# A change to a kernel

A Trainium2 kernel in raw Bass. Each change is traced through the code before it is run; then its result is given, and at the end why.

## The inputs

From the reference program:

~~~python
D_MODEL = 1024
BATCH = 1
SEQ = 512
DEPTH = 2
HEAD_DIM = 64
MOBA_HEADS = 8
SB_HEADS = 8
MOBA_WIDTH = MOBA_HEADS * HEAD_DIM
SB_WIDTH = SB_HEADS * HEAD_DIM
ATTN_IN = 3 * (MOBA_WIDTH + SB_WIDTH)
ATTN_OUT = MOBA_WIDTH + SB_WIDTH
MOBA_BLOCK = 256
MOBA_TOPK = 3
MOBA_Q_CHUNK = 32
SB_Q_BLOCK = 128
ROPE_THETA = 500000.0
ROPE_DIMS = HEAD_DIM // 4
GDN_HEADS = 8
GDN_HEAD_DIM = 128
GDN_WIDTH = GDN_HEADS * GDN_HEAD_DIM
GDN_IN = 4 * GDN_WIDTH + 2 * GDN_HEADS
GDN_CONV = 4
GDN_CHUNK = 64
FFN_HIDDEN = -(-8 * D_MODEL // (3 * 256)) * 256
N_EVEN = (DEPTH + 1) // 2
N_ODD = DEPTH // 2
EPS = 1e-6
GRID_W = 64
CTX_LEN = 256
N_GROUPS = 4
GROUP_W = D_MODEL // N_GROUPS
A_HEADS = GROUP_W // HEAD_DIM
A_KV_HEADS = A_HEADS // 2
A_WINDOW = 128
BLK = 128
CONV_CH = GROUP_W
CONV_K = 31
C_HEADS = GROUP_W // HEAD_DIM
C_QK_DIM = HEAD_DIM // 2
C_V_DIM = HEAD_DIM
D_HEADS = GROUP_W // HEAD_DIM
NA_KH = 8
NA_KW = 16
FFN_HIDDEN_2 = -(-8 * D_MODEL // (3 * 256)) * 256
def setup_inputs(seed=0):
    out = dict(first_inputs(seed))
    for name, value in second_inputs(seed + 1).items():
        if name != "x":
            out[name + "_2"] = value
    return out
def setup_inputs(seed=0):
    import zlib
    import numpy as np
    out = dict(_drawn_inputs(seed))
    spreads = {}
    factors = {'norm_mix_g': 2.925,
     'gdn_norm_g': 5.172,
     'attn_sink_2': 8.0,
     'conv_b_2': 8.0,
     'conv_ln_g_2': 3.568,
     'conv_ln_b_2': 21.39,
     'diff_lq1_2': 8.0,
     'diff_lk1_2': 8.0,
     'diff_lq2_2': 8.0,
     'diff_lk2_2': 8.0,
     'diff_subln_g_2': 4.237,
     'na_rpb_2': 44.154,
     'norm_ffn_g': 3.169}
    for name, (base, spread) in spreads.items():
        noise = np.random.default_rng([zlib.crc32(name.encode()), seed]).standard_normal(out[name].shape)
        drawn = base * np.exp(spread * noise) if base else spread * noise
        out[name] = jnp.asarray(drawn.astype(out[name].dtype))
    for name, factor in factors.items():
        out[name] = (out[name] * factor).astype(out[name].dtype)
    return out
~~~

## The kernel

This version passes the check below. Parts that the changes do not touch are left out, as marked.

~~~python
from contextlib import ExitStack
import numpy as np
import concourse.bass as bass
from concourse import mybir
F32 = mybir.dt.float32
F32R = mybir.dt.float32r
I32 = mybir.dt.int32
ALU = mybir.AluOpType
ACT = mybir.ActivationFunctionType
AX_X = mybir.AxisListType.X
P = 128
D = 1024
DC = D // P
T = 512
TC = 256
TA = T + TC
NT = T // P
F = 2816
FC = F // P
# ... lines 20 to 23 left out
SLOTS = 4
TILE = DC * 256
UP = FC // 2
# ... lines 27 to 55 left out
    for layer in range(4):
# ... lines 57 to 74 left out
def build_program(nc, w_tiles, d_tiles, xT, ctxT, positions, consts, params, rope_tables, bias_tables, outT):
    COUNT = {step[0]: step[2] for step in linear_plan()}
    G0, E0, at, read = {}, {}, 0, 8
# ... lines 78 to 80 left out
        G0[name], FROM[name] = at, FROM[again] if again else seen[kind]
# ... lines 82 to 86 left out
    with ctx:
        def sb(name, shape, dt=F32):
            return ctx.enter_context(nc.sbuf_tensor(name, shape, dt))
        def sem(name):
            return ctx.enter_context(nc.semaphore(name))
        with ExitStack() as rounded:
            RING_R = rounded.enter_context(nc.sbuf_tensor("RING_R", [P, SLOTS, TILE], F32R))
        ring = sb("ring", [P, SLOTS, TILE])
        X = sb("X", [P, DC, TA])
# ... lines 96 to 104 left out
        with ExitStack() as mixer:
            def part(name, shape, dt=F32):
                return mixer.enter_context(nc.sbuf_tensor(name, shape, dt))
# ... lines 108 to 114 left out
        with ExitStack() as ffn:
            def part(name, shape, dt=F32R):
                return ffn.enter_context(nc.sbuf_tensor(name, shape, dt))
            with ExitStack() as heads:
                O_HI = heads.enter_context(nc.sbuf_tensor("O_HI", [P, DC, TA], F32R))
                O_LO = heads.enter_context(nc.sbuf_tensor("O_LO", [P, DC, TA], F32R))
            with ExitStack() as hidden:
                HID_HI = hidden.enter_context(nc.sbuf_tensor("HID_HI", [P, UP, T], F32R))
                HID_LO = hidden.enter_context(nc.sbuf_tensor("HID_LO", [P, UP, T], F32R))
            with ExitStack() as side_in:
                side_in.enter_context(nc.sbuf_tensor("CTX_GAP", [P, 11 * TA], F32R))
                CTX_HI = side_in.enter_context(nc.sbuf_tensor("CTX_HI", [P, DC, TC], F32R))
                CTX_LO = side_in.enter_context(nc.sbuf_tensor("CTX_LO", [P, DC, TC], F32R))
            NORMED = part("NORMED", [P, DC, T], F32)
# ... lines 129 to 134 stand in the diff
            NORM_SUM = part("NORM_SUM", [P, TA], F32)
            NORM_SQ = part("NORM_SQ", [P, 2, TA], F32)
            part("GAP", [P, 3200 - 4 * TA])
            with ExitStack() as units:
                units.enter_context(nc.sbuf_tensor("UNIT_GAP", [P, 2 * TILE], F32R))
                U_HI = units.enter_context(nc.sbuf_tensor("U_HI", [P, 2, TILE // 2], F32R))
                U_LO = units.enter_context(nc.sbuf_tensor("U_LO", [P, 2, TILE // 2], F32R))
            W_HI, W_LO = part("W_HI", [P, 2, TILE]), part("W_LO", [P, 2, TILE])
            H_HI, H_LO = part("H_HI", [P, DC, T]), part("H_LO", [P, DC, T])
# ... lines 144 to 153 left out
        x_loaded = sem("x_loaded")
        ctx_loaded = sem("ctx_loaded")
        tile_loaded = [sem(f"tile_loaded{s}") for s in range(SLOTS)]
        tile_done = sem("tile_done")
# ... lines 158 to 166 left out
        def sig(name):
            if name not in scratch:
                scratch[name] = sem(name)
            return scratch[name]
# ... lines 171 to 177 left out
        def over_tiles(eng, n, body, chain=None):
# ... lines 179 to 194 left out
        def over_pairs(eng, n, first, second, chain=None, steps=0):
            base = chain.n if chain else 0
            with eng.Fori(0, n // 2) as i:
                if chain:
                    chain.n = i * (2 * steps) + base
                for v in range(2):
                    first(i * 2 + v, v, i)
                    second(i * 2 + v, v, i)
            if chain:
                chain.n = base + steps * n
# ... lines 205 to 223 left out
        def wait_tile(pe, name, u, i):
            g = G0[name] + u
            pe.wait_ge(tile_loaded[g % SLOTS], (i + g // SLOTS + 1) * 16)
            return g % SLOTS
        def pe_feature_tiles(pe, name, src, segs, n, first=0, chunks=2, nb=None, ready=None):
# ... lines 229 to 231 left out
            def body(t, u, i):
# ... lines 233 to 243 left out
                mm.then_inc(tile_done, 1)
            over_tiles(pe, n, body)
        def act_copy_tiles(act, name, dst, segs, n, first=0, chunks=2, nb=None, scale=1.0):
            g0 = G0[name] + first
# ... lines 248 to 250 left out
            def body(t, u, i):
                act.wait_ge(tile_done, t + (g0 + 1))
# ... lines 253 to 269 left out
        def act_token_tiles(act, name, dst, tokens, n, first, cols=256, nb=4, col0=0):
            g0 = G0[name] + first
# ... lines 272 to 280 left out
        SPLIT, _n = {}, 0
# ... lines 282 to 293 left out
        def side(name):
            return COUNT[name] > OWN[name]
        def parts_of(name):
            return DOWN if name.startswith("down") else TILE
        def round_tile(act, name, u, i, m, used=None):
# ... lines 299 to 307 left out
        def rest_tile(eng, name, u, i, m, used=None):
            g = G0[name] + u
            apart = 2 if side(name) else 1
            b = (SPLIT[name] + (u // apart if not isinstance(m, int) else m)) % 2
            eng.wait_ge(sig("tile_rounded"), m + (SPLIT[name] + PIECES))
            w = parts_of(name)
            eng.tensor_tensor(W_LO[:, b, 0:w], ring[:, g % SLOTS, 0:w], W_HI[:, b, 0:w].bitcast(F32),
                              ALU.subtract).then_inc(sig("tile_split"), 1)
        def opens(name):
            return name in NEXT.values() and name.startswith("up") and name.endswith("00")
        def over_own(eng, name, body, between=None, chain=None, steps=0, apart_first=False):
            pairs = side(name)
            n = OWN[name]
            per = 2 if pairs else SLOTS
            apart = SLOTS // per
            first = 1 if apart_first else 0
            def step(m, v, i):
                if pairs and between:
                    between(m, v * apart + 1, i)
                body(m, v * apart, i)
            for m in range(first):
                step(m, m, 0)
            rounds = (n - 1 - first) // per
            base = chain.n if chain else 0
            if rounds:
                with eng.Fori(0, rounds) as i:
                    if chain:
                        chain.n = i * (per * steps) + base
                    for v in range(first, first + per):
                        step(i * per + v, v, i)
            if chain:
                chain.n = base + per * steps * rounds
            for m in range(first + rounds * per, n):
                step(m, m, 0)
        def next_own(eng, name, split, m, u, i):
            if split is rest_tile and takes_rest(name) == "gpsimd" and eng is not nc.gpsimd:
                return
            n = OWN[name]
            if not isinstance(m, int) or m < n - 1:
                split(eng, name, u + (2 if side(name) else 1), i, m + 1)
            elif name in NEXT:
                split(eng, NEXT[name], 0, 0, 0, G0[name] + (2 if side(name) else 1) * (n - 2) + 1)
        def pe_three(pe, o, w, hi, lo, x_hi, x_lo, n, wait=None):
# ... lines 351 to 357 left out
        def pe_three_pair(pe, o, w, cols, hi, lo, x_hi, x_lo, n, wait=None, issued=None):
            for k in range(n):
                if wait:
                    wait(k)
                for j in range(2):
                    to = PS[:, o + j * 512:o + j * 512 + w]
                    mm = pe.matmul(to, hi[:, cols(k, j)], x_hi(k), start=k == 0, stop=False)
                    if issued:
                        issued(k, j, mm)
                    pe.matmul(to, hi[:, cols(k, j)], x_lo(k), start=False, stop=False)
                    mm = pe.matmul(to, lo[:, cols(k, j)], x_hi(k), start=False, stop=k == n - 1)
            return mm
        def tile_cols(k, j):
# ... lines 371 to 376 left out
        def pe_out(pe, name, segs):
# ... lines 378 to 384 left out
            for m in range(OWN[name]):
# ... lines 386 to 388 left out
                if m == 0:
                    (c0, w), later = segs[0], segs[1:]
                    for p0 in range(0, DC, side_by_side):
# ... lines 392 to 396 left out
                        for p in range(p0, p0 + side_by_side):
                            if p // 2 < PIECES - 1:
                                pe.wait_ge(sig("piece_split"), b_p + p // 2 + 1)
                            else:
                                pe.wait_ge(sig("tile_split"), SPLIT[name] + 1)
                            pe.wait_ge(sig("heads_split"), b + p + 1)
                            for j in range(2):
# ... lines 404 to 407 left out
                                if p == DC - 1 and not later:
                                    mm.then_inc(tile_done if j else sig("out_first_done"), 1)
                    if not later:
                        continue
                else:
                    pe.wait_ge(sig("tile_split"), SPLIT[name] + m + 1)
                for j in range(2):
# ... lines 415 to 417 left out
                    mm.then_inc(tile_done if j else sig("out_first_done"), 1)
# ... lines 419 to 422 left out
        def act_out(act, name, segs, chain):
# ... lines 424 to 428 left out
            for x in range(PIECES):
                round_piece(act, name, x, heads_order(name)[2 * x] // 2)
                for k in heads_order(name)[2 * x:2 * x + 2]:
# ... lines 432 to 435 left out
                    act.activation(O_HI[:, k, 0:width], H[:, k, 0:width], ACT.Copy).then_inc(sig("heads_rounded"), 1)
# ... lines 437 to 454 left out
        def round_piece(act, name, n, x):
            g, b = G0[name], SPLIT[name] % 2
            if n == 0:
                act.wait_ge(tile_loaded[g % SLOTS], (g // SLOTS + 1) * 16)
                act.wait_ge(tile_done, g)
            c = slice(x * TILE // PIECES, (x + 1) * TILE // PIECES)
            act.activation(W_HI[:, b, c], ring[:, g % SLOTS, c], ACT.Copy).then_inc(
                sig("tile_rounded") if n == PIECES - 1 else sig("piece_rounded"), 1)
        def rest_piece(pool, name, n, x):
            g, b = G0[name], SPLIT[name] % 2
            if n == PIECES - 1:
                pool.wait_ge(sig("tile_rounded"), SPLIT[name] + PIECES)
# ... lines 467 to 469 left out
            pool.tensor_tensor(W_LO[:, b, c], ring[:, g % SLOTS, c], W_HI[:, b, c].bitcast(F32), ALU.subtract).then_inc(
                sig("tile_split") if n == PIECES - 1 else sig("piece_split"), 1)
# ... lines 472 to 481 left out
        def dve_out(dve, name, gate, segs):
# ... lines 483 to 486 left out
            for p, k in enumerate(heads_order(name)):
# ... lines 488 to 490 left out
                dve.tensor_tensor(O_LO[:, k, 0:width], H[:, k, 0:width], O_HI[:, k, 0:width].bitcast(F32),
                                  ALU.subtract).then_inc(sig("heads_split"), 1)
            b = base("dve", "out_first_done", OWN[name])
            for m in range(OWN[name]):
                for j in range(2):
                    if j or len(segs) == 2:
                        dve.wait_ge(tile_done, G0[name] + m + 1)
# ... lines 498 to 504 left out
        def pe_up(pe, layer, name, w):
            e0 = E0[name]
            normed = wait_normed(pe) if name[-1] == "0" else None
            def product(m, u, i, beside=None):
                v = u // (2 if side(name) else 1)
                b = (SPLIT[name] + v) % 2
                pe.wait_ge(sig("tile_split"), m + (SPLIT[name] + 1))
                pe.wait_ge(evac_done, m + (e0 - 1))
                per = products_per_tile(layer + 1, half)
# ... lines 514 to 525 stand in the diff
                              ahead_of, issued).then_inc(tile_done, 2 if side(name) and isinstance(m, int) and m == UP - 1 else 1)
            half = int(name[-1])
            if side(name):
                if half == 0:
                    pe_rows(pe, layer + 1, name)
                product(0, 0, 0)
                with pe.Fori(0, (UP - 3) // 2) as i:
# ... lines 533 to 538 left out
        def act_up(act, name, w):
            g0, e0 = G0[name], E0[name]
            apart = 2 if side(name) else 1
            def body(m, u, i):
# ... lines 543 to 545 left out
                act.wait_ge(tile_done, i * SLOTS + (g0 + u + 1))
# ... lines 547 to 549 left out
                act.activation(HID_HI[:, bass.ds(m, 1), 0:w], HIDDEN[:, v:v + 1, 0:w], ACT.Copy).then_inc(sig("hidden_rounded"), 1)
            over_own(act, name, body, apart_first=opens(name))
        def dve_up(dve, layer, name, w, chain):
            apart = 2 if side(name) else 1
            b = base("dve", "gate_silu", UP)
# ... lines 555 to 561 stand in the diff
                dve.wait_ge(sig("hidden_rounded"), m + (b2 + 1))
# ... lines 563 to 573 stand in the diff
            def wait_hidden(k):
                if k in (0, UP - 1):
                    pe.wait_ge(sig("hidden_split"), b_h + (UP if k else UP - 1))
            def product(m, u, i):
                b, o = (SPLIT[name] + u) % 2, 1024 + (u % 2) * 512
                pe.wait_ge(sig("tile_split"), m + (SPLIT[name] + 1))
                pe.wait_ge(evac_done, m + (e0 - 1))
                col = lambda k: slice(k * P, (k + 1) * P)
                pe_three(pe, o, w, lambda k: W_HI[:, b, col(k)], lambda k: W_LO[:, b, col(k)],
# ... lines 583 to 602 left out
        def closing_columns(layer, name):
            return (T, TC) if name[-2] == "1" else (0, TA if layer == 1 else T)
# ... lines 605 to 611 stand in the diff
                over_own(pool, name, body, apart_first=opens(name))
        def act_round(act, name):
            over_own(act, name, lambda m, u, i: next_own(act, name, round_tile, m, u, i))
        def act_beside(act, layer, name, k):
            if name == "down201":
                act_split_chunk(act, NORMED_CTX, TC, MOD[:, layer % 2, 3 * DC:4 * DC, 1], k)
            elif name == "down211":
                act_split_chunk(act, NORMED_4, T, MOD[:, (layer + 1) % 2, 0:DC, 0], k, bufs=4)
        def dve_beside(dve, layer, name, k):
            if name == "down201":
                if k == 0:
                    dve.wait_ge(sig("norm_rstd"), RSTD_NO["up200"])
# ... lines 624 to 637 left out
        def act_down(act, layer, name, chain):
# ... lines 639 to 647 left out
            for m in range(DC + 1):
                if m < DC:
                    next_own(act, name, round_tile, m, m, 0)
                elif name == "down211":
                    first_in_halves(act, LAST)
                elif both:
                    round_in(act, 2, 0, done)
                if m:
                    act.wait_ge(evac_done, E0[name] + m)
                    if both:
                        act_both_square(act, m - 1)
# ... lines 659 to 665 stand in the diff
                return
            act_rstd(act, closing_bank(name), c0, width, chain)
            act_beside(act, layer, name, DC - 1)
        def pool_down(pool, layer, name):
# ... lines 670 to 673 left out
            for m in range(DC):
                if takes_rest(name) == "gpsimd":
                    next_own(pool, name, rest_tile, m, m, 0)
                if m >= 2:
                    pool_add(pool, m - 1, width)
        def dve_down(dve, layer, name, gate, c0, w, chain):
            g0 = G0[name]
            after = "after_" + name
            def body(m, u, i):
                next_own(dve, name, rest_tile, m, u, i)
                if after in G0 and isinstance(m, int) and m == DC - 2:
# ... lines 685 to 690 stand in the diff
                                         scalar=gate[:, bass.ds(m, 1)], in1=X[:, bass.ds(m, 1), c0:c0 + w],
                                         op0=ALU.mult, op1=ALU.add).then_inc(evac_done, 1)
            if not closes(name):
                over_own(dve, name, body)
                return
            for m in range(DC):
                if name == "down101" and m >= 2:
                    dve_both_add(dve, m - 1)
                body(m, m, 0)
# ... lines 700 to 705 stand in the diff
        def act_square(act, k, c0, w):
            b = base("act", "norm_added", DC - 2) if k == 0 else BASE["act", "norm_added"] - (DC - 2)
# ... lines 708 to 711 left out
            act.activation(to, X[:, k, c0:c0 + w], ACT.Square).then_inc(sig("norm_squared"), 1)
# ... lines 713 to 747 left out
        def act_both_square(act, k):
# ... lines 749 to 751 left out
            act.activation(to, X[:, k, 0:T], ACT.Square, scale=BOTH_SCALE[:, k:k + 1]).then_inc(sig("both_squared"), 1)
# ... lines 753 to 783 left out
        def act_split_chunk(act, normed, w, shift, k, hi=H_HI, bufs=DC):
            act.wait_ge(sig("split_norm_scaled"), base("act", "split_norm_scaled", 1) + 1)
            act.activation(hi[:, k, 0:w], normed[:, k % bufs, 0:w], ACT.Identity, bias=shift[:, k:k + 1]).then_inc(
                sig("split_norm_rounded"), 1)
        def round_second(act, name, n):
            apart = 2 if side(name) else 1
            g, b = G0[name] + apart, (SPLIT[name] + 1) % 2
            if n == 0:
                act.wait_ge(tile_loaded[g % SLOTS], (g // SLOTS + 1) * 16)
                act.wait_ge(tile_done, G0[name])
            c = slice(n * TILE // 4, (n + 1) * TILE // 4)
# ... lines 795 to 804 stand in the diff
            dve_scaled_chunk(dve, NORMED, 0, T, gain, 0, rstd=rstd)
            dve_scaled_chunk(dve, NORMED, 0, T, gain, 1, rstd=rstd)
            for k in range(DC):
                if name == "attn_in" and k in FIRST_PIECES:
                    rest_first_piece(dve, FIRST_PIECES.index(k))
# ... lines 810 to 815 stand in the diff
        def round_first_piece(act, n):
            g, c = G0["attn_in"], piece_cols(n)
            if n == 0:
                act.wait_ge(tile_loaded[g % SLOTS], (g // SLOTS + 1) * 16)
            act.activation(W_HI[:, 0, c], ring[:, g % SLOTS, c], ACT.Copy).then_inc(sig("tile_rounded"), 1)
        def rest_first_piece(dve, n):
            g, c = G0["attn_in"], piece_cols(n)
            dve.wait_ge(sig("tile_rounded"), n + 1)
            ins = dve.tensor_tensor(W_LO[:, 0, c], ring[:, g % SLOTS, c], W_HI[:, 0, c].bitcast(F32), ALU.subtract)
            if n == PIECES - 1:
                ins.then_inc(sig("tile_split"), 1)
        def dve_scaled_chunk(dve, normed, c0, w, gain, k, bufs=DC, rstd=None):
# ... lines 828 to 830 left out
        def dve_rest_chunk(dve, normed, w, shift, k, hi=H_HI, lo=H_LO, bufs=DC):
# ... lines 832 to 834 left out
            dve.scalar_tensor_tensor(out=lo[:, k, 0:w], in0=normed[:, k % bufs, 0:w], scalar=shift[:, k:k + 1],
                                     in1=hi[:, k, 0:w].bitcast(F32), op0=ALU.add,
                                     op1=ALU.subtract).then_inc(sig("chunk_normed"), 1)
        def vectors(layer, first=True):
# ... lines 839 to 858 left out
        def dve_row_tile(dve, layer, name, n, u, i):
            g = G0[name] + u
            dve.wait_ge(sig("rows_spread"), 2 * layer if layer else 1)
            dve.wait_ge(tile_loaded[g % SLOTS], (i + g // SLOTS + 1) * 16)
            vs = len(vectors(layer, name[-1] == "0"))
            for v in range(vs):
                for j in range(2):
                    d = base("dve", "row_product", 1)
                    if d >= 2:
                        dve.wait_ge(sig("row_product"), d - 1)
                    ins = dve.tensor_tensor_reduce(out=ROW_DUMPS[d % 2], in0=ring[:, g % SLOTS, j * 1024:(j + 1) * 1024], in1=ROWS[v if layer else 1],
                                                   scale=1.0, scalar=0.0, op0=ALU.mult, op1=ALU.add,
                                                   accum_out=MOD[:, layer % 2, n * 2 + j:n * 2 + j + 1, v])
                    ins.then_inc(sig("row_product"), 1)
        def pe_ada0(pe):
# ... lines 874 to 877 left out
            pe.drain().then_inc(tile_done, ADA_START)
# ... lines 879 to 895 left out
        def pe_attn_in(pe):
            e0 = E0["attn_in"]
            normed = wait_normed(pe)
            def start(m, v):
                if not isinstance(m, int) or m:
                    pe.wait_ge(sig("tile_split"), m + (SPLIT["attn_in"] + 1))
                pe.wait_ge(evac_done, m + (e0 - 1))
                return W_HI[:, (SPLIT["attn_in"] + v) % 2, :], W_LO[:, (SPLIT["attn_in"] + v) % 2, :]
            def features(m, v):
                hi, lo = start(m, v)
                pe_three_pair(pe, v * 1024, T, tile_cols, hi, lo, lambda k: H_HI[:, k, :], lambda k: H_LO[:, k, :],
                              DC, normed if isinstance(m, int) and m == 0 else None).then_inc(tile_done, 2)
# ... lines 908 to 912 left out
            for m in range(8, 12):
                hi, lo = start(m, m % 2)
                for a in range(NT):
                    tok, col = slice(a * P, (a + 1) * P), lambda k: slice(k * 256, (k + 1) * 256)
                    mm = pe_three(pe, (m % 2) * 1024 + a * 256, 256, lambda k: H_HI[:, k, tok], lambda k: H_LO[:, k, tok],
                                  lambda k: hi[:, col(k)], lambda k: lo[:, col(k)], DC)
                mm.then_inc(tile_done, 3)
        def act_sines(act, chain):
# ... lines 921 to 923 left out
            act.activation(SIN1, SIN1, ACT.Copy, scale=const("sign")).then_inc(sig("angles_done"), 1)
# ... lines 925 to 937 stand in the diff
                    act.wait_ge(ctx_loaded, 16)
                if m == 9:
                    act.wait_ge(evac_done, E0["attn_in"] + 8)
                    act.activation(QK1[:, 8:12, :], QK1[:, 8:12, :], ACT.Copy, scale=0.125)
                if m == 11:
                    act_sines(act, chain)
                act.wait_ge(tile_done, g0 + attn_at(m) + 1)
                act.activation(V1[:, :, (m - 8) * 256:(m - 7) * 256],
                               PS[:, (m % 2) * 1024:(m % 2 + 1) * 1024].rearrange("p (a c) -> p a c", a=NT),
                               ACT.Copy).then_inc(evac_done, 1)
        def dve_attn_in(dve, chain):
            for m in range(8):
                dve_row_tile(dve, 0, "attn_in", m + ADA_START, 2 * m + 1, 0)
            for m in range(8, 12):
                for n, u in attn_ada(m):
                    dve_row_tile(dve, 0, "attn_in", n, u, 0)
                if m == 8:
                    dve_angles(dve, chain, COS1, 0.25)
                if m == 9:
# ... lines 957 to 963 stand in the diff
            dve.wait_ge(sig("row_product"), b)
# ... lines 965 to 972 left out
        def dve_ada_end(dve, layer, name, chain, tiles=ADA):
# ... lines 974 to 1578 left out
        def act_stick(act, chain):
# ... lines 1580 to 1593 left out
            def copy(h):
                off = (h % 2) * 64
                act.wait_ge(sig("stick_heads_ready"), h + 1)
                act.activation(H[off:off + 64, 4 + h // 2, 0:T], PS[off:off + 64, 3072:3072 + T],
                               ACT.Copy).then_inc(sig("stick_heads_copied"), 1)
# ... lines 1599 to 1654 left out
        QEXP = HF[:, 4096 + 8 * P:4096 + 12 * P]
        SEL = lambda v, c, h: v[:, c * GH + h:c * GH + h + 1]
# ... lines 1657 to 1681 stand in the diff
                           ACT.Copy).then_inc(sig("half_rounded"), 1)
        def rest_half(pool, p, j):
            pool.wait_ge(sig("half_rounded"), p * 2 + (j + 1))
# ... lines 1685 to 1693 stand in the diff
            return v[:, c * P:(c + 1) * P]
        def by_chunk(v):
# ... lines 1696 to 1703 left out
        def pe_gdn_in(pe):
            e0 = E0["gdn_in"]
            normed = wait_normed(pe)
            def half(p, j, o, start=None):
                pe.wait_ge(sig("half_split"), p * 2 + (j + 1))
                col = lambda k: slice(k * P, (k + 1) * P)
                return pe_three(pe, o, T, lambda k: U_HI[:, j, col(k)], lambda k: U_LO[:, j, col(k)],
                                lambda k: H_HI[:, k, :], lambda k: H_LO[:, k, :], DC, start)
# ... lines 1712 to 1731 left out
                    mm = pe.matmul(blk(products_bank(h), c), k(c), k(c), start=True, stop=True)
                mm.then_inc(sig("products_ready"), 1)
# ... lines 1734 to 1745 stand in the diff
                        mm = pe.transpose(PS[:, 3584 + a * P:3584 + (a + 1) * P], GATES[:, a * P:(a + 1) * P], ident)
                    mm.then_inc(sig("gates_turned"), 1)
                if p >= 9 and p < 13:
                    system(2 * (p - 9))
                half(p, 1, o + 512).then_inc(tile_done, 1)
# ... lines 1751 to 1758 left out
        def act_gdn_in(act, chain):
            g0 = G0["gdn_in"]
# ... lines 1761 to 1766 left out
            def decay(h):
# ... lines 1768 to 1770 left out
                ins.then_inc(sig("gaps_ready"), 1)
# ... lines 1772 to 1782 stand in the diff
                if p == 4:
                    act.activation(GATES, src[:, 0, :], ACT.Copy).then_inc(evac_done, 1)
                    act.wait_ge(evac_done, E0["gdn_in"] + p + 1)
                    act.drain().then_inc(sig("gates_copied"), 1)
                    silu(3)
                elif p < 13:
                    n = CONVOLVED.index(p)
                    act.wait_ge(sig("convolved"), n + 7)
                    act.activation(CONV_IN[n % 2][:, :, 3:3 + T], src, ACT.Copy).then_inc(evac_done, 1)
# ... lines 1792 to 1797 left out
                if p == 5:
                    act.wait_ge(sig("gates_turned"), 1)
                    act.activation(AB, PS[:, 3584:4096].rearrange("p (c n) -> p c n", c=NT)[:, :, 0:2 * GH],
                                   ACT.Copy).then_inc(sig("ab_copied"), 1)
# ... lines 1802 to 1821 left out
        def pool_gdn_in(pool):
# ... lines 1823 to 1827 left out
            for p in range(17):
                if 5 <= p < 9:
# ... lines 1830 to 1833 left out
                        pool.wait_ge(sig("l2_summed"), x)
# ... lines 1835 to 1841 stand in the diff
                if p < 16:
                    rest_half(pool, p + 1, 1)
                if 9 <= p < 13:
# ... lines 1845 to 1850 stand in the diff
            w = par("gconv").rearrange("p (k n) -> p k n", k=4)
# ... lines 1852 to 2028 left out
        def act_gdn_inverse(act):
# ... lines 2030 to 2052 left out
            def half(h):
                act.wait_ge(sig("half_product"), h + 1)
                if h == 0:
                    act.wait_ge(sig("halves_cleared"), 3)
                if h >= 3:
                    act.wait_ge(sig("half_update"), h - 2)
                to, src = by_chunk(HALVES[h % 3]), by_chunk(bank(h % 2))
                act.activation(to[:, :, 0:64], src[:, :, 0:64], ACT.Copy)
                act.activation(to[64:P, :, 64:P], src[64:P, :, 64:P], ACT.Copy).then_inc(sig("half_copied"), 1)
# ... lines 2062 to 2260 left out
        def dve_gdn_out(dve):
            dve.wait_ge(sig("o_rstd"), 1)
            dve.wait_ge(sig("gates_moved"), GH)
            def normed(h):
# ... lines 2265 to 2337 left out
        def pe_in(pe, layer):
            b = base("pe", "in_split", len(IN_HALVES))
            normed, ctx_normed = wait_normed(pe), wait_normed(pe)
# ... lines 2341 to 2671 left out
        def _(sp):
            sp.dma_start(PR[:, :], params).then_inc(params_loaded, 16)
            sp.dma_start(CN[:, 0:2 * P], consts[:, 0:2 * P]).then_inc(params_loaded, 16)
# ... lines 2675 to 2680 left out
                    return sig("tile_split"), SPLIT[name] + m + 1
# ... lines 2682 to 2687 left out
                    return sig("tile_split"), i * (SLOTS // apart) + (SPLIT[name] + u // apart + 1)
                return tile_done, i * SLOTS + (G0[name] + u + 1)
            order = [(name, t) for name, _, n, _, _, _ in linear_plan() for t in range(n)]
            for name, kind, n, _, step, _ in linear_plan():
                src, width = (w_tiles, TILE) if kind == "w" else (d_tiles, DOWN)
                def load(u, i, last):
                    if last:
                        sp.wait_ge(*read_off(*last))
                    slot = (G0[name] + u) % SLOTS
                    sp.dma_start(ring[:, slot:slot + 1, 0:width],
                                 src[bass.ds((i * SLOTS + u) * step + FROM[name], 1), :, :]
                                 .rearrange("a p c -> p a c")).then_inc(tile_loaded[slot], 16)
                def load_one(t):
                    g = G0[name] + t
                    if t == 0 and name == "gdn_out":
                        sp.wait_ge(sig("vnew_ready"), 2 * NT)
                    if t == 1 and name == "gdn_out":
                        sp.wait_ge(sig("out_ready"), 2 * NT)
                    if t == 2 and name in ("attn_out", "out2", "out3"):
                        tasks = causal_tasks() if name == "attn_out" else mixer_tasks(int(name[3]))
                        q_items = len(pair_table(tasks)[1])
# ... lines 2709 to 2718 stand in the diff
                    load_one(t)
                    if name == "attn_in" and t == 0:
                        sp.dma_start(CN[:, 2 * P:], consts[:, 2 * P:]).then_inc(consts_loaded, 16)
                    if name == "attn_in" and t == 1:
                        sp.dma_start(POS.bitcast(I32), positions.to_broadcast([P, T])).then_inc(tables_loaded, 16)
                        sp.dma_start(X[:, :, T:TA], ctxT).then_inc(ctx_loaded, 16)
                if name == "attn_in":
                    with sp.Fori(1, 5) as i:
# ... lines 2727 to 2738 left out
            for k in range(DC):
                sp.wait_ge(sig("out_normed"), k + 1)
                sp.dma_start(outT[:, k, :], H[:, k, 0:T]).then_inc(stored, 16)
            sp.wait_ge(stored, 16 * DC)
# ... lines 2743 to 2777 left out
        def _(act):
# ... lines 2779 to 2783 left out
            for layer in range(4):
                segs = SEG1 if layer < 2 or layer == LAST else SEG2
                if layer == 0:
                    act.preload_act_table_set("natural_log_exp_and_others")
                    act.wait_ge(x_loaded, 16)
# ... lines 2789 to 2792 left out
                    for n in range(2):
# ... lines 2794 to 2803 stand in the diff
                    act_ctx_norm(act, mod[:, 0:DC, 1])
# ... lines 2805 to 2890 left out
        def _(pool):
            ph = Phase()
            for layer in range(4):
                segs = SEG1 if layer < 2 or layer == LAST else SEG2
                if layer == 0:
# ... lines 2896 to 2900 left out
                    ph.end(pool)
# ... lines 2902 to 2908 stand in the diff
                    ph.end(pool)
# ... lines 2910 to 2991 left out
    for layer in range(4):
# ... lines 2993 to 3079 left out
~~~

## The check

Each version is built for the chip and then run in the instruction-level simulator with its race detector on. The run must end, and the outputs must be finite and agree with the reference within bounds. A version can fail by a data race, a semaphore race, a deadlock, NaN or inf, wrong values, a read of memory that it has not written, or a refusal by the build. The simulator fills memory that was never written with NaN and refuses most reads of bytes that still belong to an earlier tile.

## Change 1, to the kernel above

~~~diff
--- before.py
+++ after.py
@@ -129,6 +129,8 @@
             part("HIDDEN_REST", [P, (2 * UP - DC) * T])
             with ExitStack() as side_norm:
                 NORMED_CTX = side_norm.enter_context(nc.sbuf_tensor("NORMED_CTX", [P, DC, TC], F32))
+            with ExitStack() as first_rest:
+                GDN_LO = first_rest.enter_context(nc.sbuf_tensor("GDN_LO", [P, TILE], F32R))
             GATED = part("GATED", [P, 2, T], F32)
             HIDDEN = part("HIDDEN", [P, 2, T], F32)
             NORM_RSTD = part("NORM_RSTD", [P, TA], F32)
@@ -514,12 +516,12 @@
                 def ahead_of(k):
                     if normed and (not side(name) or isinstance(m, int) and m == 0):
                         normed(k)
-                    if side(name) and k == 4 and not (isinstance(m, int) and m == 0):
+                    if side(name) and k == DC - 1 and not (isinstance(m, int) and m == 0):
                         pe.wait_ge(sig("row_product"), products_until(layer + 1, half) + (m - 1) * per + per)
                     if side(name) and k == DC - 1 and isinstance(m, int) and m == UP - 1:
                         pe.wait_ge(sig("row_product"), products_until(layer + 1, half) + m * per + per)
                 def issued(k, j, mm):
-                    if side(name) and k == 4 and j == 0 and not (isinstance(m, int) and m == 0):
+                    if side(name) and k == DC - 1 and j == 0 and not (isinstance(m, int) and m == 0):
                         mm.then_inc(tile_done, 1)
                 pe_three_pair(pe, (v % 2) * 1024, w, tile_cols, W_HI[:, b, :], W_LO[:, b, :],
                               lambda k: H_HI[:, k, 0:w], lambda k: H_LO[:, k, 0:w], DC,
@@ -555,7 +557,10 @@
             b2 = base("dve", "hidden_rounded", UP)
             def body(m, u, i):
                 v = u // apart % 2
-                next_own(dve, name, rest_tile, m, u, i)
+                if opens(name) and isinstance(m, int) and m == 0:
+                    rest_second(dve, name)
+                else:
+                    next_own(dve, name, rest_tile, m, u, i)
                 dve.wait_ge(sig("gate_silu"), m + (b + 1))
                 dve.tensor_tensor(HIDDEN[:, v, 0:w], GATED[:, v, 0:w], PS[:, v * 1024 + 512:v * 1024 + 512 + w],
                                   ALU.mult).then_inc(evac_done, 1)
@@ -563,11 +568,14 @@
                 dve.tensor_tensor(HID_LO[:, bass.ds(m, 1), 0:w], HIDDEN[:, v:v + 1, 0:w],
                                   HID_HI[:, bass.ds(m, 1), 0:w].bitcast(F32), ALU.subtract).then_inc(sig("hidden_split"), 1)
             if not side(name):
-                over_own(dve, name, body)
+                over_own(dve, name, body, apart_first=opens(name))
                 return
             for m in range(UP):
-                dve_row_tile(dve, layer + 1, name, m + int(name[-1]) * (UP + 1), 2 * m + 1, 0)
+                if m or not opens(name):
+                    dve_row_tile(dve, layer + 1, name, m + int(name[-1]) * (UP + 1), 2 * m + 1, 0)
                 body(m, 2 * m, 0)
+                if m == 0 and opens(name):
+                    dve_row_tile(dve, layer + 1, name, int(name[-1]) * (UP + 1), 1, 0)
         def pe_down(pe, layer, name, w):
             e0 = E0[name]
             b_h = base("pe", "hidden_split", UP)
@@ -605,7 +613,7 @@
         def pool_rest(pool, name):
             def body(m, u, i):
                 if opens(name) and isinstance(m, int) and m == 0:
-                    rest_second(pool, name)
+                    return
                 else:
                     next_own(pool, name, rest_tile, m, u, i)
             if takes_rest(name) == "gpsimd":
@@ -659,7 +667,11 @@
                     if both and m == DC:
                         round_in(act, 2, 1, done)
                         act_both_rstd(act, chain)
+                    if name == "down001" and m == DC - 1:
+                        round_first_gdn(act)
                     act_square(act, m - 1, c0, width)
+                    if name == "down001" and m == DC - 1:
+                        round_second_gdn(act)
                     if m < DC:
                         act_beside(act, layer, name, m - 1)
             if both:
@@ -685,6 +697,8 @@
                     dve_row_tile(dve, layer + 1, after, int(name[-1]) * (UP + 1) + UP, 0, 0)
                 if closes(name) and m:
                     dve_beside(dve, layer, name, m - 1)
+                if name == "down001" and m == DC - 1:
+                    rest_first_gdn(dve)
                 dve.wait_ge(tile_done, i * SLOTS + (g0 + u + 1))
                 o = 1024 + (u % 2) * 512
                 dve.scalar_tensor_tensor(out=X[:, bass.ds(m, 1), c0:c0 + w], in0=PS[:, o:o + w].rearrange("p (a c) -> p a c", a=1),
@@ -700,6 +714,8 @@
             dve_beside(dve, layer, name, DC - 1)
             if after in G0:
                 dve_ada_end(dve, layer + 1, after, chain)
+            if name == "down001":
+                rest_half(dve, 1, 0)
             if name == "down101":
                 dve_both_gain(dve, chain)
                 dve_first_rests(dve, 2)
@@ -795,10 +811,8 @@
             ins = act.activation(W_HI[:, b, c], ring[:, g % SLOTS, c], ACT.Copy)
             if n == 3:
                 ins.then_inc(sig("tile_rounded"), 1)
-        def rest_second(pool, name):
-            pool.wait_ge(sig("chunk_normed"), CHUNKS[name])
-            rest_tile(pool, name, 2 if side(name) else 1, 0, 1)
-        CHUNKS = {"up000": 2 * DC, "up100": 4 * DC, "up200": 7 * DC, "up300": 11 * DC}
+        def rest_second(dve, name):
+            rest_tile(dve, name, 2 if side(name) else 1, 0, 1)
         def dve_split_norm(dve, name, gain, shift):
             rstd = BOTH_RSTD if name == "in2" else None
             dve.wait_ge(sig("norm_rstd"), RSTD_NO[name])
@@ -810,6 +824,8 @@
                 dve_rest_chunk(dve, NORMED, T, shift, k)
                 if k + 2 < DC:
                     dve_scaled_chunk(dve, NORMED, 0, T, gain, k + 2, rstd=rstd)
+            if name == "attn_in":
+                rest_second(dve, name)
         FIRST_PIECES = (0, 1, 3, 5)
         def piece_cols(n):
             return slice(n * TILE // PIECES, (n + 1) * TILE // PIECES)
@@ -925,13 +941,18 @@
             act.preload_act_table_set("natural_log_exp_and_others")
         def act_attn_in(act, chain):
             g0 = G0["attn_in"]
-            def features(m, v, i):
-                next_own(act, "attn_in", round_tile, m, 2 * v, i)
-                act.wait_ge(tile_done, i * 4 + (g0 + 2 * v + 1))
+            def features(m, v, u, i):
+                if not isinstance(m, int) or m:
+                    next_own(act, "attn_in", round_tile, m, u, i)
+                act.wait_ge(tile_done, i * SLOTS + (g0 + u + 1))
                 act.activation(QK1[:, bass.ds(m * 2, 2), :],
                                PS[:, v * 1024:(v + 1) * 1024].rearrange("p (j c) -> p j c", j=2),
                                ACT.Copy).then_inc(evac_done, 1)
-            over_pairs(act, 8, features, lambda m, v, i: None)
+            features(0, 0, 0, 0)
+            with act.Fori(0, 3) as i:
+                features(i * 2 + 1, 1, 2, i)
+                features(i * 2 + 2, 0, 4, i)
+            features(7, 1, 14, 0)
             for m in range(8, 12):
                 attn_next(act, round_tile, m)
                 if m == 8:
@@ -957,7 +978,10 @@
                     dve_angles(dve, chain, SIN1, 0.0)
             dve_first_end(dve, chain, 2 * ADA_START, 2 * ADA)
         def pool_attn_in(pool):
-            over_pairs(pool, 8, lambda m, v, i: next_own(pool, "attn_in", rest_tile, m, 2 * v, i), lambda m, v, i: None)
+            with pool.Fori(0, 3) as i:
+                next_own(pool, "attn_in", rest_tile, i * 2 + 1, 2, i)
+                next_own(pool, "attn_in", rest_tile, i * 2 + 2, 4, i)
+            next_own(pool, "attn_in", rest_tile, 7, 14, 0)
             for m in range(8, 12):
                 attn_next(pool, rest_tile, m)
         def dve_first_end(dve, chain, a, b):
@@ -1657,25 +1681,26 @@
         def gdn_chunk(p):
             return 8 + 2 * p if p < 4 else 2 * (p - 5) if p < 9 else 2 * p - 2
         CONVOLVED = [0, 1, 2, 3, 5, 6, 7, 8, 9, 10, 11, 12]
-        def round_halves(act, t, u, i):
-            g = G0["gdn_in"] + u
+        def round_first_gdn(act):
+            g = G0["gdn_in"]
+            act.wait_ge(tile_loaded[g % SLOTS], (g // SLOTS + 1) * 16)
+            act.wait_ge(tile_done, G0["down001"] + DC - 1)
+            act.activation(W_HI[:, 0, :], ring[:, g % SLOTS, :], ACT.Copy).then_inc(sig("half_rounded"), 2)
+        def rest_first_gdn(dve):
+            dve.wait_ge(sig("half_rounded"), 2)
+            dve.tensor_tensor(GDN_LO[:, :], ring[:, G0["gdn_in"] % SLOTS, :], W_HI[:, 0, :].bitcast(F32),
+                              ALU.subtract).then_inc(sig("half_split"), 2)
+        def round_second_gdn(act):
+            g = G0["gdn_in"] + 1
+            act.wait_ge(tile_loaded[g % SLOTS], (g // SLOTS + 1) * 16)
             for j in range(2):
-                if j == 0:
-                    act.wait_ge(tile_loaded[g % SLOTS], (i + g // SLOTS + 1) * 16)
-                if isinstance(t, int) and t == 0:
-                    act.wait_ge(tile_done, G0["gdn_in"])
-                else:
-                    if j == 0:
-                        act.wait_ge(sig("half_done"), t)
-                    else:
-                        act.wait_ge(tile_done, t + G0["gdn_in"])
                 act.activation(U_HI[:, j, :].rearrange("p (k c) -> p k c", k=DC), half_tile(g % SLOTS, j),
                                ACT.Copy).then_inc(sig("half_rounded"), 1)
         def round_half(act, p, j):
             g = G0["gdn_in"] + p
             if j == 0:
                 act.wait_ge(tile_loaded[g % SLOTS], (g // SLOTS + 1) * 16)
-                act.wait_ge(sig("half_done"), p)
+                act.wait_ge(sig("half_done"), p - 1)
             else:
                 act.wait_ge(tile_done, p + G0["gdn_in"])
             act.activation(U_HI[:, j, :].rearrange("p (k c) -> p k c", k=DC), half_tile(g % SLOTS, j),
@@ -1685,9 +1710,6 @@
             pool.tensor_tensor(U_LO[:, j, :].rearrange("p (k c) -> p k c", k=DC), half_tile((G0["gdn_in"] + p) % SLOTS, j),
                                U_HI[:, j, :].rearrange("p (k c) -> p k c", k=DC).bitcast(F32),
                                ALU.subtract).then_inc(sig("half_split"), 1)
-        def rest_halves(pool, t, u):
-            for j in range(2):
-                rest_half(pool, t, j)
         def half_tile(slot, j):
             return ring[:, slot, :].rearrange("p (k c) -> p k c", k=DC)[:, :, j * P:(j + 1) * P]
         def blk(v, c):
@@ -1734,12 +1756,17 @@
             for p in range(17):
                 pe.wait_ge(evac_done, e0 + p - 1)
                 o = p % 2 * 1024
+                if p == 0:
+                    pe.wait_ge(sig("half_split"), 2)
+                    pe_three_pair(pe, o, T, tile_cols, W_HI[:, 0, :], GDN_LO, lambda k: H_HI[:, k, :], lambda k: H_LO[:, k, :],
+                                  DC, normed).then_inc(tile_done, 1)
+                    continue
                 if p == 4:
                     half(p, 0, o).then_inc(sig("half_done"), 1)
                     pe.wait_ge(sig("half_split"), 2 * p + 2)
                     pe.drain().then_inc(tile_done, 1)
                     continue
-                half(p, 0, o, normed if p == 0 else None).then_inc(sig("half_done"), 1)
+                half(p, 0, o).then_inc(sig("half_done"), 1)
                 if p == 5:
                     pe.wait_ge(sig("gates_copied"), 1)
                     for a in range(NT):
@@ -1772,11 +1799,11 @@
                 act.wait_ge(sig("gaps_ready"), h + 1)
                 act.activation(LOWER[:, h, :], LOWER[:, h, :], ACT.Exp, scale=-1.0).then_inc(sig("decay_ready"), 1)
             for p in range(17):
-                if p < 16:
+                if 0 < p < 16:
                     round_half(act, p + 1, 0)
                 if 9 <= p < 13:
                     decay(2 * (p - 9))
-                if p < 16:
+                if 0 < p < 16:
                     round_half(act, p + 1, 1)
                 src = PS[:, p % 2 * 1024:p % 2 * 1024 + 1024].rearrange("p (j c) -> p j c", j=2)
                 act.wait_ge(tile_done, p + g0 + 1)
@@ -1835,7 +1862,9 @@
                     for n in range(2):
                         k = GQ[:, 8 + 2 * x + n, :]
                         pool.tensor_tensor(SQUARES[n], k, k, ALU.mult).then_inc(sig("l2_squared"), 1)
-                if p < 16:
+                if p == 0:
+                    pool.wait_ge(sig("chunk_normed"), 3 * DC)
+                elif p < 16:
                     rest_half(pool, p + 1, 0)
                 if 9 <= p < 13:
                     masked(2 * (p - 9))
@@ -1845,6 +1874,7 @@
                     masked(2 * (p - 9) + 1)
         def dve_gdn_in(dve, chain):
             e0 = E0["gdn_in"]
+            dve.wait_ge(tile_done, G0["gdn_in"] + 1)
             dve.memset(CONV_IN[0][:, :, 0:3], 0.0)
             dve.memset(CONV_IN[1][:, :, 0:3], 0.0).then_inc(sig("convolved"), 8)
             dve.wait_ge(sig("convolved"), 8)
@@ -2709,10 +2739,9 @@
                         sp.wait_ge(sig("pair_maxima_scored"), base("sp", "pair_maxima_scored", q_items) + q_items)
                     load(t, 0, (*order[g - SLOTS], 0) if g >= SLOTS else None)
                 if name == "ada0":
-                    for t in range(SLOTS):
-                        load_one(t)
-                    sp.dma_start(X[:, :, 0:T], xT).then_inc(x_loaded, 16)
-                    for t in range(SLOTS, n):
+                    for t in range(n):
+                        if t == SLOTS - 1:
+                            sp.dma_start(X[:, :, 0:T], xT).then_inc(x_loaded, 16)
                         load_one(t)
                     continue
                 for t in range(min(n, SLOTS)):
@@ -2794,10 +2823,9 @@
                         round_first_piece(act, n)
                 mod = MOD[:, layer % 2, :, :]
                 if layer < 2:
-                    if layer == 1:
-                        round_halves(act, 0, 0, 0)
                     act_split_norm(act, T, mod[:, 0:DC, 0], layer == 1, None if layer else
-                                   lambda k: round_first_piece(act, 2 + k // 2) if k in (0, 2) else None)
+                                   lambda k: round_first_piece(act, 2 + k // 2) if k in (0, 2) else None,
+                                   None if layer else "attn_in")
                 else:
                     if layer < LAST:
                         act_split_norm(act, T, mod[:, 0:DC, 0], False, lambda k: act_block_rstd(act, chain, k))
@@ -2902,7 +2930,6 @@
                     pool_pairs(pool, causal_tasks())
                     ph.end(pool)
                 elif layer == 1:
-                    rest_halves(pool, 0, 0)
                     pool_gdn_in(pool)
                     pool.wait_ge(sig("half_split"), 34)
                     pool.memset(XT_ROWS, 0.0).then_inc(sig("x_cleared"), 1)
~~~

### Trace

1. Hunks in order.
- GDN_LO, [128, 2048] F32R, starts where GATED starts.
- `pe_up`: the `row_product` wait and the early `tile_done` move from k=4 to k=7.
- `dve_up`: DVE takes `rest_second` at m=0, and row tile 0 follows body 0.
- `pool_rest`: Pool skips m=0.
- `act_down`, `dve_down`: gdn_in tile 0 and tile 1 are rounded during down001; DVE takes their first rests.
- `rest_second`: it moves to DVE without the `chunk_normed` wait; `dve_split_norm` calls it for attn_in.
- attn_in: ACT and Pool loops are peeled so that own tile 1 is prepared in the norm phase.
- gdn_in: `round_half` waits for p-1; PE p=0 is one whole-tile product; Pool p=0 waits for chunk_normed 24; DVE waits before the CONV_IN memset.
- SP: the X load moves before tile 3 of ada0. `act_split_norm` gets an extra "attn_in"; old halves calls go.

2. GDN_LO space. GATED and HIDDEN are 2*512 floats each, 2048 together, equal to TILE. The stack closes, so the overlay adds no bytes. DVE's last HIDDEN read is in up001; PE's down001 products wait for the `hidden_split` behind it and DVE waits for their `tile_done`, and ACT's HIDDEN read is awaited through `hidden_rounded`. GATED was read by DVE itself, before the same `hidden_split`. NORMED_CTX is used in down201. The writer is `rest_first_gdn` and the reader is PE p=0 after `half_split` 2. The bytes are written before they are read.

3. W_HI[:, 0] in `round_first_gdn`. With own counts attn_in 12, attn_out 4, up 11, down 8, up 11, SPLIT["down001"] is 46. Tile 6 then uses buffer 0 and tile 7 buffer 1. These counts come partly from left-out lines. `act.wait_ge(tile_done, G0["down001"] + DC - 1)` covers tiles 0 to 6, so buffer 0 is free.

4. U_HI and U_LO. The gap is 2*TILE, so U_HI lies on W_LO[:, 0] and U_LO on W_LO[:, 1]. `round_second_gdn` writes W_LO[:, 0] after the same tile 6 wait. `rest_half(dve, 1, 0)` writes W_LO[:, 1], used by tile 7; DVE waited for tile_done G0+8 in body 7. Clean.

5. Counts in gdn_in. `half_rounded`: 2, 3, 4, then two per p. `rest_half` waits for p*2+j+1: 3 and 4 for p=1, 5 for p=2. `half_split`: 2+2+15*2=34, the total Pool waits for. `half_done` is 0 after p=0 and 1 after p=1; round_half(2, 0) waits for 1, round_half(16, 0) for 15. Half j=1 waits for `tile_done` of tile p-1. These agree.

6. Can Pool's half_split for (1,1) pass DVE's for (1,0)? Different engines increment one semaphore. Pool first does `pool.wait_ge(sig("chunk_normed"), 3 * DC)`. DVE raises that in the gdn norm, after dve_down and its rest_half. Ordered by that line.

7. Deadlock in down001? ACT m=7 waits for DVE body 6 and PE tile 6, plus gdn_in tile 0 loaded; DVE body 7 waits for half_rounded 2 from ACT. The ring slots freed belong to down001 tiles near 5 and 6, already split by then. No cycle shows.

8. `pe_up` with late row_product. Product m needs row tiles 0 to m-1, and the last product its own too. For an opening up, DVE runs body 0 and then row tile 0; body 0 needs product 0 and hidden rounding only. Product 1 then gets tile_split from `rest_second` and its row products. The last product increments `tile_done` by 2 as before. No cycle.

9. tile_split in an opening up. May DVE's tile 1 increment pass Pool's tile 0? `dve_split_norm` starts on `norm_rstd`, built from sums; `pool_add` puts them on Pool in down phases, and the out phase's are not printed. If Pool does them there too, its tile 0 rest precedes the last of them. May Pool's tile 2 pass DVE's tile 1? ACT rounds tile 2 in body 1, after body 0 read HIDDEN, which DVE wrote after `rest_second`. This direction is ordered.

10. The same question in attn_in. SPLIT is 0. Tile 0's pieces raise `tile_rounded` to 4 and DVE raises `tile_split` to 1 at k=5. That increment precedes DVE's scaling of chunk 7, for which ACT waits in `act_split_chunk`, so later ACT work is behind it.
Tile 1: ACT's round_second gives `tile_rounded` 5; DVE waits for 5 and raises `tile_split` after the loop, behind the chunk_normed of chunk 7.
Tile 2: Pool's first trip calls next_own with m=1, u=2, so rest_tile(u=4, m=2), waiting for `tile_rounded` 6 only.

11. What leads to tile_rounded 6? ACT features(0) waits for g0+1, evacuates, then features(1) rounds tile 2. Its buffer-0 wait is left out, but the NEXT call's `(n - 2) + 1` shows a reuse distance of two tiles, so tile 0. PE product 0 skips the tile_split wait (m is int 0) and needs chunk_normed up to chunk 7. That increment is before DVE's rest_second, not after. ACT's own round_second is also before it. SP's reload of the u=4 slot needs the split of tile 0, as far as the printed return expressions show.

12. So the chain is: DVE chunk 7 -> PE product 0 -> ACT evacuation -> ACT round tile 2 -> Pool rest tile 2 -> tile_split+1. In parallel: DVE chunk 7 -> DVE rest_second -> tile_split+1. Nothing joins them. PE product 1 waits for `tile_split` 2, and either increment can lift the count from 1 to 2. In the old code Pool made both increments in its own order; the peeled loops remove that. W_LO[:, 1] would then be read without an ordering against DVE's write. By duration DVE's 2048-element subtract normally finishes first, so values would be right on the usual timing.

13. Could evac_done close it? PE waits for evac_done e0 before product 1, raised by ACT features(0), which does not depend on DVE's rest either. It stays open.

14. Remaining: the CONV_IN memset waits for PE p=0, protecting the overlay. PE p=0 uses banks 0 and 1, one 512-column output each. X lands earlier in untouched memory. Operands of the new DVE and ACT instructions are all SBUF and of matching widths. These hold.

15. Weighing: the gdn part is carefully ordered. The attn_in handover of `tile_split` from DVE to Pool has no printed ordering, and a race detector working by order rather than time should report the semaphore first. The doubt is in the left-out `round_tile` wait and attn_in load lines, which could supply an edge. Forecast: a semaphore race on tile_split.

Verdict before the run: it fails with a semaphore race (chance of passing: 42 in 100).

### Result

The version failed with a semaphore race.

~~~text
SemaphoreRace: Pool (I-22649) increments semaphore 118:tile_split from 2 to 3 and is not ordered after PE (I-1164)'s wait for it >= 2, which can be met by DVE (I-18614) (incremented it to 2) and also by this update: on hardware the wait may pass after either.
~~~

## Trying a fix

Step 12 found it: semaphore 118 is `tile_split`; PE I-1164 waits for 2, DVE I-18614 makes 1 to 2, Pool I-22649 makes 2 to 3. Pool must first wait for DVE's count. Step 9's unproved handover, Pool's tile 0 to DVE's `rest_second`, gets the mirrored wait.

~~~diff
--- before.py
+++ after.py
@@ -813,4 +813,5 @@
                 ins.then_inc(sig("tile_rounded"), 1)
         def rest_second(dve, name):
+            dve.wait_ge(sig("tile_split"), SPLIT[name] + 1)
             rest_tile(dve, name, 2 if side(name) else 1, 0, 1)
         def dve_split_norm(dve, name, gain, shift):
@@ -979,4 +980,5 @@
             dve_first_end(dve, chain, 2 * ADA_START, 2 * ADA)
         def pool_attn_in(pool):
+            pool.wait_ge(sig("tile_split"), 2)
             with pool.Fori(0, 3) as i:
                 next_own(pool, "attn_in", rest_tile, i * 2 + 1, 2, i)
~~~

Before Pool's first increment in attn_in only DVE's two can lift `tile_split` to 2, so Pool's third comes after both counted increments. DVE's wait asks only for tile 0's split, which PE product 0 needs anyway and which does not depend on `rest_second`; no cycle appears. No space or count changes. A hidden second fault, in the gdn overlay or another left-out ordering, is the main doubt. Chance of passing: 70 in 100.

The patched version passed the check.

The run confirms that Pool's wait closes the reported race, and no other fault showed; it was not run on a chip. The patch cures the fault and keeps the change, giving up, in attn_in, only Pool's freedom to split tile 2 before DVE has split tile 1. DVE's wait in `rest_second` was not tested alone: in attn_in DVE's own increment meets it, and in the opening up phases its need rests on left-out lines.

## Why change 1 failed

The rule: a later increment is safe if it is ordered after the wait, or after the increments which that wait counted. Pool's was ordered after neither. Before the change Pool made the increments for tiles 1 and 2 in program order, which kept the count in step with the tiles.

On a chip the fault is real, because engines meet only through semaphores and PE could read an unfinished `W_LO[:, 1]`. It needs DVE to be later than the whole PE, ACT, Pool chain, which is unlikely (not run).

The trace in hindsight. Steps 11 and 12 decided it and hold. Step 13 is false in one detail: PE product 1 waits for evac_done e0, the count before attn_in's first evacuation, and `features(0, 0, 0, 0)` raises it to e0 + 1, which product 2 waits for. Its conclusion stands, since neither value depends on DVE's rest of tile 1. Step 8 says "only" too strongly: body 0 also waits for `tile_rounded` in `rest_second` and for `gate_silu`. In the printed lines neither wait asks for row tile 0, so its conclusion is not touched. Steps 3, 6, 9 and 11 rest partly on left-out lines. The result settles the doubt in step 15: no left-out line in `round_tile` or the attn_in loads supplies the missing edge. On step 9's question about tile 0 in the opening up phases, the patched version puts a wait there and so does not show whether the order already held.

To carry over. When one of several increments of a counting semaphore moves to another engine, check that the next increment, on the engine that keeps it, is ordered after the moved one or after the wait that counts the moved one, not merely after work that precedes the moved one.
